# A change to a kernel

A Trainium2 kernel in raw Bass for eight cores. Each change is traced through the code before it is run; then its result is given, and at the end why.

## The inputs

From the reference program:

~~~python
D_MODEL = 1024
BATCH = 8
SEQ = 2048
DEPTH = 1
DEC_BATCH = 4
DEC_SEQ = 4096
PAST_LEN = 128
N_MEM = 256
A_HEADS = 8
A_KV_HEADS = 2
A_GROUP = A_HEADS // A_KV_HEADS
A_HEAD_DIM = 64
A_HALF_WIN = 128
B_GROUPS = ((128, 1), (512, 4), (2048, 16))
B_N_GROUPS = 3
B_HEADS_PER_GROUP = 4
B_HEAD_DIM = 128
M_HEADS = 4
M_HEAD_DIM = 128
N_BRANCH = 3
BRANCH_WIDTH = D_MODEL // 2
D_FF = 4 * D_MODEL
EPS = 1e-6
NEG_INF = -1e30
A_Q_W = A_HEADS * A_HEAD_DIM
A_KV_W = A_KV_HEADS * A_HEAD_DIM
B_W = B_N_GROUPS * B_HEADS_PER_GROUP * B_HEAD_DIM
M_Q_W = M_HEADS * M_HEAD_DIM
GATE_W = N_BRANCH * D_MODEL
PROJ_WIDTHS = (A_Q_W, A_KV_W, A_KV_W, B_W, B_W, B_W, M_Q_W, GATE_W)
IN_WIDTH = A_Q_W + 2 * A_KV_W + 3 * B_W + M_Q_W + GATE_W
kernel_name = 'hybrid_gated_parallel_encoder'
def setup_inputs(seed: int = 0) -> dict:
    key = jax.random.key(seed)
    ks = jax.random.split(key, 24)
    f32 = jnp.float32
    def nrm(k, shape, scale):
        return jax.random.normal(k, shape, f32) * scale
    def gain(k, shape):
        return 1.0 + 0.05 * jax.random.normal(k, shape, f32)
    return {
        'x_prompt': nrm(ks[0], (BATCH, SEQ, D_MODEL), 1.0),
        'x_sample': nrm(ks[1], (DEC_BATCH, DEC_SEQ, D_MODEL), 1.0),
        'mem_prompt': nrm(ks[2], (BATCH, N_MEM, D_MODEL), 1.0),
        'mem_sample': nrm(ks[3], (DEC_BATCH, N_MEM, D_MODEL), 1.0),
        'g_mix': gain(ks[4], (DEPTH, D_MODEL)),
        'g_mem': gain(ks[5], (DEPTH, D_MODEL)),
        'w_in': nrm(ks[6], (DEPTH, D_MODEL, IN_WIDTH), D_MODEL ** -0.5),
        'b_gate': nrm(ks[7], (DEPTH, N_BRANCH, D_MODEL), 0.1),
        'w_mem_kv': nrm(ks[8], (DEPTH, D_MODEL, 2 * M_HEADS * M_HEAD_DIM), D_MODEL ** -0.5),
        'gq_a': gain(ks[9], (DEPTH, A_HEAD_DIM)),
        'gk_a': gain(ks[10], (DEPTH, A_HEAD_DIM)),
        'sink_a': nrm(ks[11], (DEPTH, A_HEADS), 0.5),
        'gq_b': gain(ks[12], (DEPTH, B_HEAD_DIM)),
        'gk_b': gain(ks[13], (DEPTH, B_HEAD_DIM)),
        'gq_m': gain(ks[14], (DEPTH, M_HEAD_DIM)),
        'gk_m': gain(ks[15], (DEPTH, M_HEAD_DIM)),
        'w_branch': nrm(ks[16], (DEPTH, N_BRANCH, BRANCH_WIDTH, D_MODEL), BRANCH_WIDTH ** -0.5),
        'w_out': nrm(ks[17], (DEPTH, D_MODEL, D_MODEL), D_MODEL ** -0.5),
        'g_mlp': gain(ks[18], (DEPTH, D_MODEL)),
        'w_up': nrm(ks[19], (DEPTH, D_MODEL, D_FF), D_MODEL ** -0.5),
        'w_down': nrm(ks[20], (DEPTH, D_FF, D_MODEL), D_FF ** -0.5),
    }
~~~

## The kernel

This version passes the check below. Parts that the changes do not touch are left out, as marked.

~~~python
import numpy as np
import ml_dtypes
from collections import namedtuple
from contextlib import ExitStack
import concourse.bass as bass
import concourse.mybir as mybir
from concourse.bass_utils import run_bass_kernel_spmd
F32 = mybir.dt.float32
BF16 = mybir.dt.bfloat16
AF = mybir.ActivationFunctionType
ALU = mybir.AluOpType
NPBF = ml_dtypes.bfloat16
NT = 4096
D = 1024
NMEM = 512
EPS = 1e-6
TT = 512
NTT = NT // TT
QTA = 256
B_DIL = (1, 4, 16)
C_QA, C_KA, C_VA, C_QB, C_KB, C_VB, C_QM, C_GT = 0, 512, 640, 768, 2304, 3840, 5376, 5888
P_GMIX, P_GMEM, P_GMLP, P_BG, P_GQA, P_GKA, P_GQB, P_GKB, P_GQM, P_GKM, P_SINK, P_HALFB, P_SINKE, P_EDGE, P_N = \
    0, 8, 16, 24, 48, 49, 50, 51, 52, 53, 54, 62, 86, 94, 98
SHIFT_A = 8.0
SHIFT_B = 11.5
SC_A = 0.125
SC_B = float(128 ** -0.5)
# ... lines 28 to 35 left out
NE = 2
NGOB = 5
RB = 3
# ... lines 39 to 44 stand in the diff
        self.eng = eng
        self.passed = {}
    def wait_ge(self, sem, value):
        if value > self.passed.get(id(sem), 0):
            self.eng.wait_ge(sem, value)
            self.passed[id(sem)] = value
# ... lines 51 to 55 left out
    def put(self, kind, *key):
        self.count[kind] = self.count.get(kind, 0) + 1
        self.no[(kind,) + key] = self.count[kind]
        self.items.append((kind,) + key)
class Pump:
    def __init__(self, work, steps):
        self.work, self.rate, self.due, self.i = work, len(work) / steps, 0.0, 0
    def step(self):
        out = []
        self.due += self.rate
        while self.i < len(self.work) and self.i + 0.5 <= self.due:
            out.append(self.work[self.i])
            self.i += 1
        return out
    def rest(self):
        out = self.work[self.i:]
        self.i = len(self.work)
        return out
def weight_tables():
    w = {"kv": ("in", C_KA, 256, 0), "qa": ("in", C_QA, 512, 1), "kb0": ("in", C_KB, 512, 2),
         "mk": ("mem", 0, 512, 0), "mv": ("mem", 512, 512, 1), "qb0": ("in", C_QB, 512, 2),
# ... lines 77 to 81 left out
    following, before, nth, newest = {}, {}, {}, {}
    for name in w:
        slot = w[name][3]
        if slot in newest:
            following[newest[slot]] = name
            before[name] = newest[slot]
        nth[name] = nth[newest[slot]] + 1 if slot in newest else 1
        newest[slot] = name
    return w, following, before, nth
def feature_units():
    units, after = [], {}
    def feat(t, w, wcol, gcol, hd, arr, c, dil=1, row=0):
# ... lines 94 to 118 stand in the diff
        units.append(U("mv", 0, s, "mv", 0, 0, 0, None, 0, 1, 0))
    row = 0
    for name, arr, g, gcol in (("qb0", "QB", 0, P_GQB), ("qm", "QM", 0, P_GQM), ("kb1", "KB", 1, P_GKB),
                               ("qb1", "QB", 1, P_GQB), ("kb2", "KB", 2, P_GKB), ("qb2", "QB", 2, P_GQB)):
        for c in range(4):
            for t in range(NTT):
                feat(t, name, 128 * c, gcol, 128, arr, 4 * g + c, B_DIL[g], row)
            if B_DIL[g] > 1:
                row += 1
    return units, after
# ... lines 129 to 181 left out
def build_program():
    nc = bass.Bass("TRN2", target_bir_lowering=False)
    dt_in = lambda n, s, d=F32: nc.dram_tensor(n, s, d, kind="ExternalInput").ap()
    dt_s = lambda n, s, d=BF16: nc.dram_tensor(n, s, d, kind="Internal").ap()
# ... lines 186 to 189 left out
    w_br_d = dt_in("w_branch", [1536, D])
    w_out_d = dt_in("w_out", [D, D])
    w_up_d = dt_in("w_up", [D, 4096])
    w_dn_d = dt_in("w_down", [4096, D])
    par_d = dt_in("params", [128, P_N])
    ident_d = dt_in("ident", [128, 128], BF16)
    wa_d = dt_in("wa_tab", [128, 8, 384], BF16)
    we_d = dt_in("we_tab", [128, 4, 8, 128], BF16)
# ... lines 198 to 201 left out
    QA = dt_s("sQA", [4, 128, NT])
    KA = dt_s("sKA", [128, NT])
# ... lines 204 to 207 left out
    VB = dt_s("sVB", [3, NT, 512])
    OT = dt_s("sOT", [NTT, 128, 12, TT])
    RD = dt_s("sRD", [NTT, 4, TT], F32)
    H2T = dt_s("sH2T", [NTT, 128, 4, 8 * 128])
    WU = dt_s("sWU", [D, 4096])
    WBR = dt_s("sWBR", [1536, D])
    WOUT = dt_s("sWOUT", [D, D])
    WD = dt_s("sWD", [4096, D])
    with ExitStack() as es:
# ... lines 217 to 231 left out
        def sems(name, count):
            return [sem("%s%d" % (name, i)) for i in range(count)]
        bank = [es.enter_context(nc.psum_tensor("p_b%d" % i, [128, 512], F32)) for i in range(8)]
# ... lines 235 to 240 left out
        wt = ring("wt", 3, [128, 8, 512], BF16, 66, 8)
        MKT = place("MKT", [128, 4, NMEM], BF16, 90)
        MV = place("MV", [128, 4, 512], BF16, 94)
        VA2 = place("VA2", [128, 32, 2, 192], BF16, 98)
# ... lines 245 to 251 left out
        xn = ring("xn", 2, [128, D], BF16, 194, 2)
# ... lines 253 to 260 left out
        KAr = place("KAr", [128, 2, NT], BF16, 154)
        WAt = place("WAt", [128, 8, 384], BF16, 170)
        WEt = place("WEt", [128, 4, 8, 128], BF16, 176)
        qtz = ring("qtz", 2, [128, 4, 2, QTA], BF16, 184, 4)
# ... lines 265 to 267 left out
        Dacc = place("Dacc", [128, 2048], F32, 122)
# ... lines 269 to 273 left out
        rB = place("rB", [128, 512], F32, 152)
# ... lines 275 to 298 left out
        put, no, count = plan.put, plan.no, plan.count
        W, following, preceding, nth = weight_tables()
        units, after = feature_units()
# ... lines 302 to 316 left out
        mem_end = max(i for i, u in enumerate(units) if u.kind == "mv")
# ... lines 318 to 329 left out
        def fill_g(f):
# ... lines 331 to 344 left out
            if k < 3 and c == 3 and t == NTT - 1:
                final_use["g%d" % k] = fill_no[f]
                put("wload", following["g%d" % k])
            gate_late.append(len(gates) - 1)
# ... lines 349 to 360 stand in the diff
            put("xn", j)
            put("xtr", j)
        for j in range(4, 8):
            put("xload", j)
        put("wload", "kb0")
        for ui in range(nu):
            put("proj", ui)
            put("first", ui)
            if final_use[units[ui].w] == ui and units[ui].w in following:
                put("wload", following[units[ui].w])
            if ui >= 2:
                put("rest", ui - 2)
            if ui >= 1:
                for e in after.get(ui - 1, []):
# ... lines 375 to 384 stand in the diff
        steps = []
        groups = [0]
# ... lines 387 to 390 left out
        nqt = NT // QTA
        for qt in range(nqt):
            if 1 <= qt and qt + 1 < nqt:
                ahead.setdefault(len(a_steps) + 1, []).append(("qzload", qt + 1))
# ... lines 395 to 404 left out
        for qt in range(2):
# ... lines 406 to 412 left out
        for qt in range(NTT):
# ... lines 414 to 431 left out
        b_steps, starts, tiles = [], [], []
# ... lines 433 to 461 left out
        for q4 in range(4):
# ... lines 463 to 474 left out
        for si in range(RB, len(starts)):
            ahead.setdefault(starts[si - RB + 1] + 3, []).append(("bload", si))
        tile_first, tile_final = {}, {}
        for i, it in enumerate(b_steps):
            tile_first.setdefault(it["ti"], n_am + i)
            tile_final[it["ti"]] = n_am + i
        g_work = [("g", k, c, t) for k in range(4) for c in range(4) for t in range(NTT)]
        for t in range(NTT):
            for k in (4, 5):
                for c in range(4):
                    g_work.append(("g", k, c, t))
                    if k == 4 and c == 2 and 1 <= t <= 5:
# ... lines 487 to 493 stand in the diff
            fill_g(f)
        while gate_late:
# ... lines 496 to 501 left out
        n_m, n_rows = 8 * NTT, 4 * NTT
        made = [0]
        def merge_step():
            m = made[0]
            if m < n_m:
                if m + 4 < n_m:
                    put("grow", m + 4)
# ... lines 509 to 531 stand in the diff
            if j >= 1:
                put("h2tr", j - 1)
            merge_step()
            put("ystore3", j)
            if j >= 1:
                put("h2store", j - 1)
# ... lines 538 to 543 stand in the diff
            put("dnload", i)
        for t in range(NTT):
            for c in range(32):
# ... lines 547 to 552 left out
                if c == 3 and t + 1 < NTT:
# ... lines 554 to 564 left out
        for i, it in enumerate(steps):
# ... lines 566 to 587 left out
        def tile_parts(ti):
            kind, g, r, p0, S2 = tiles[ti]
# ... lines 590 to 602 left out
        for item in plan.items:
            seen[item[0]] = seen.get(item[0], 0) + 1
            if item[0] in ("bln", "bout"):
                posts_before[item], dposts_before[item] = seen["bpost"], seen["dpost"]
            elif item[0] == "xrs":
                for j in range(item[1], item[2]):
                    no_xrs[j] = no[item]
        s_par, s_ident, s_const, s_va1, s_half, s_sinke = (sem("s_" + n) for n in
# ... lines 611 to 616 stand in the diff
                                                                    ("proj", "sqa", "cp", "sqd", "va", "ss", "ln", "rs", "qk"))
        s_sst = sems("s_sst", NSST)
        s_stg = sems("s_stg", 2)
        s_late = sems("s_late", 3)
        s_kar, s_watab, s_zero = sem("s_kar"), sem("s_watab"), sem("s_zero")
        s_qz = sems("s_qz", 2)
        s_score, s_exp, s_maskd, s_maskp, s_pv = (sem("s_" + n) for n in ("score", "exp", "maskd", "maskp", "pv"))
        s_aln, s_ars, s_ao = sem("s_aln"), sem("s_ars"), sem("s_ao")
        s_oa = sems("s_oa", 2)
        s_fill, s_vcp, s_tanh, s_gate = (sem("s_" + n) for n in ("fill", "vcp", "tanh", "gate"))
        s_vst = sems("s_vst", 2)
        s_gob = sems("s_gob", NGOB)
        s_qm = sems("s_qm", 2)
        s_mln, s_mrs, s_mo = sem("s_mln"), sem("s_mrs"), sem("s_mo")
        s_om = sems("s_om", 2)
        s_btab = sem("s_btab")
        s_bq, s_bk, s_bv = sems("s_bq", RB), sems("s_bk", RB), sems("s_bv", RB)
        s_bn, s_bd, s_bln, s_bexp, s_rst, s_rb, s_bout = (sem("s_" + n) for n in
                                                          ("bn", "bd", "bln", "bexp", "rst", "rb", "bout"))
        s_ob = sem("s_ob")
        s_mw = sems("s_mw", 5)
        s_ot = sems("s_ot", 2)
        s_gr = sems("s_gr", NG)
        s_xr, s_y3, s_h2st = sems("s_xr", NXR), sems("s_y3", NXR), sems("s_h2st", NHS)
        s_y, s_yg, s_z1, s_z, s_wa, s_res, s_sq3, s_ln3, s_rs3, s_h2, s_h2tr, s_h2c = (sem("s_" + n) for n in
            ("y", "yg", "z1", "z", "wa", "res", "sq3", "ln3", "rs3", "h2", "h2tr", "h2c"))
        s_wup, s_wdn = sems("s_wup", 4), sems("s_wdn", 4)
        s_hl = sems("s_hl", 2)
        s_x4, s_yst = sems("s_x4", 4), sems("s_yst", 4)
# ... lines 646 to 667 left out
        def tensor_program():
# ... lines 669 to 673 left out
            def scores(i):
# ... lines 675 to 678 left out
                if kind == "A":
                    if it["part"] == 0 and it["c"] == 0:
                        q.wait_ge(s_kar, 64)
                        q.wait_ge(s_zero, 4)
# ... lines 683 to 690 left out
                if kind == "A":
                    kvh, c, k0 = it["c"] // 2, it["c"], 2 * it["qt"]
# ... lines 693 to 710 left out
                elif kind == "R":
                    i2, rr, S2 = it["ti"] % RB, it["rr"], it["S2"]
# ... lines 713 to 716 left out
                else:
                    i2, S2 = it["ti"] % RB, it["S2"]
                    q0 = 64 if S2 == 0 else 0
                    for rr in range(2):
                        for hh in range(4):
                            k0, c0 = 256 * rr + 128 * (1 - S2), 256 * rr + 64 * hh
# ... lines 723 to 726 left out
            def values(i):
# ... lines 728 to 734 left out
                if kind == "A":
# ... lines 736 to 741 left out
                    nb, kvh, k0 = bank[b], it["c"] // 2, 2 * it["qt"]
# ... lines 743 to 779 left out
                elif kind == "R":
                    rr, S2 = it["rr"], it["S2"]
# ... lines 782 to 784 left out
                else:
                    S2 = it["S2"]
                    q0 = 64 if S2 == 0 else 0
                    for rr, g in enumerate(it["gis"]):
                        for hh in range(4):
                            o, c0 = 128 * hh + q0, 256 * rr + 64 * hh
# ... lines 791 to 798 left out
            def denominators(ti):
                first, S2 = tile_first[ti], tiles[ti][4]
# ... lines 801 to 813 left out
                q0 = 64 if S2 == 0 else 0
                for rr in range(2):
                    for hh in range(4):
                        c0 = 256 * rr + 64 * hh
                        h = add(hh, 128 * rr + q0, 64, probs(first + 2)[:, c0:c0 + 64], False, True)
                return h
            for item in plan.items:
                kind, key = item[0], item[1:]
                if kind == "xtr":
# ... lines 823 to 830 left out
                    for kc in range(8):
                        h = pe.transpose(out=bank_t[b][:, kc, :], in_=xn[j % 2][:, kc * 128:(kc + 1) * 128],
                                         identity=ident[:])
                    h.then_inc(s_xtr, 1)
                    freed[b] = [(s_ht, j + 1)]
                elif kind == "proj":
                    ui, = key
                    u = units[ui]
# ... lines 839 to 855 stand in the diff
                    ui, = key
                    b = 5 + ui % 2
# ... lines 858 to 860 left out
                    pe.matmul(bank[b][:, :], lhsT=(ones128 if units[ui].hd == 128 else onesblk)[:], rhs=sqb[ui % NSQ][:],
# ... lines 862 to 867 left out
                elif kind == "fill":
# ... lines 869 to 873 left out
                    q.wait_ge(s_w[W[name][3]], 16 * nth[name])
                    free_bank(b)
                    for kc in range(8):
                        st = dict(start=kc == 0, stop=kc == 7)
# ... lines 878 to 944 left out
        def scalar_program():
# ... lines 946 to 950 left out
            for item in plan.items:
# ... lines 952 to 970 left out
                elif kind == "rest" and units[key[0]].kind == "f":
# ... lines 972 to 978 left out
                    act.activation(out=l[:], in_=l[:], func=AF.Exp, scale=-0.5).then_inc(s_rs, 1)
                elif kind == "score":
# ... lines 981 to 983 left out
                    scale, shift = (SC_A, -SHIFT_A) if it["kind"] == "A" else (SC_B, -SHIFT_B)
                    n = 256 * len(a_sides(it["qt"])) if it["kind"] == "A" and it["part"] == 2 else 512
                    q.wait_ge(s_score, i + 1)
# ... lines 987 to 995 left out
                    act.activation(out=out[:, 0:n], in_=S[:, 0:n], func=AF.Exp, scale=scale, bias=shift).then_inc(s_exp, 1)
                elif kind == "aln":
# ... lines 998 to 1008 left out
                    act.activation(out=r[:], in_=r[:], func=AF.Exp, scale=-1.0).then_inc(s_ars, 1)
                elif kind == "mln":
# ... lines 1011 to 1016 left out
                    act.activation(out=r[:], in_=bank[6 + gi % 2][:, :], func=AF.Ln).then_inc(s_mln, 1)
                    q.wait_ge(s_mln, m)
                    act.activation(out=r[:], in_=r[:], func=AF.Exp, scale=-1.0).then_inc(s_mrs, 1)
                elif kind == "fill" and key[0] in fill_g_no:
# ... lines 1021 to 1026 left out
                    if g <= 2:
                        q.wait_ge(s_om[0], 16 * (NTT // 2))
                    q.wait_ge(s_fill, n + 1)
                    act.activation(out=tgb[n % 2][:], in_=bank[n % 2][:, :], func=AF.Tanh, scale=0.5,
                                   bias=par[:, P_HALFB + j:P_HALFB + j + 1]).then_inc(s_tanh, 1)
                elif kind == "bln":
                    S2, q4 = key
                    n = no[item]
                    if n == 1:
# ... lines 1036 to 1044 stand in the diff
                    x = xr[j % NXR][:]
                    q.wait_ge(s_res, 2 * (j + 1))
                    q.wait_ge(s_sq3, j)
                    act.activation(out=sqj3[:], in_=x, func=AF.Square, accum_out=st3[:, 0, j:j + 1]).then_inc(s_sq3, 1)
                    q.wait_ge(s_sq3, j + 1)
                    act.activation(out=st3[:, 1, j:j + 1], in_=st3[:, 0, j:j + 1], func=AF.Ln, scale=1.0 / D,
                                   bias=EPS).then_inc(s_ln3, 1)
                    q.wait_ge(s_ln3, j + 1)
                    act.activation(out=st3[:, 2, j:j + 1], in_=st3[:, 1, j:j + 1], func=AF.Exp,
                                   scale=-0.5).then_inc(s_rs3, 1)
                    q.wait_ge(s_h2tr, max(j - 1, 0))
                    q.wait_ge(s_rs3, j + 1)
                    act.activation(out=h2[j % 2][:], in_=x, func=AF.Copy, scale=st3[:, 2, j:j + 1]).then_inc(s_h2, 1)
# ... lines 1058 to 1063 left out
        def vector_program():
# ... lines 1065 to 1073 left out
            for item in plan.items:
# ... lines 1075 to 1080 left out
                elif kind == "xtr":
# ... lines 1082 to 1087 left out
                    dve.tensor_tensor(out=dst, in0=bank_t[xtr_bank(j)],
                                      in1=par[:, gcol:gcol + 8].unsqueeze(2).to_broadcast([128, 8, 128]),
                                      op=ALU.mult).then_inc(s_ht, 1)
                elif kind == "first" and key[0] not in sq_a:
                    ui, = key
                    u = units[ui]
                    a = bank[ui % NA]
                    if u.kind == "f":
                        q.wait_ge(s_sqd, sq_d[ui] - 1)
                        q.wait_ge(s_proj, ui + 1)
                        dve.tensor_copy(out=cpb[:], in_=a[:, :]).then_inc(s_cp, 1)
                        q.wait_ge(s_ss, feats[max(ui - NSQ + 1, 0)])
                        q.wait_ge(s_cp, sq_d[ui])
# ... lines 1101 to 1108 stand in the diff
                elif kind == "rest" and units[key[0]].kind == "f":
                    ui, = key
                    u = units[ui]
# ... lines 1112 to 1122 left out
                        o_ap = stg[u.row % 2][:, :].rearrange("p (r pos) -> p r pos", r=u.dil)[:, :, u.t * npl:(u.t + 1) * npl]
                        a_ap = a_ap.rearrange("p (pl r) -> p r pl", r=u.dil)
                        l_ap = l_ap.rearrange("p (pl r) -> p r pl", r=u.dil)
# ... lines 1126 to 1132 stand in the diff
                        dve.memset(qtz[i][0:64, :, 1, :], 0.0).then_inc(s_zero, 1)
                        dve.memset(qtz[i][64:128, :, 0, :], 0.0).then_inc(s_zero, 1)
                elif kind == "score" and key[0] in mask_d:
# ... lines 1136 to 1138 left out
                    if it["kind"] == "A":
                        q.wait_ge(s_pv, probs_free(i))
                        q.wait_ge(s_watab, 32)
# ... lines 1142 to 1173 left out
                elif kind == "apost":
# ... lines 1175 to 1178 left out
                    dve.tensor_tensor(out=o[0:64, c, :], in0=nb[0:64, 0:QTA], in1=r[0:64, :], op=ALU.mult).then_inc(s_ao, 1)
# ... lines 1180 to 1208 left out
                elif kind == "bpost":
                    gi, first, d, hs, HB, nq, nat0, S2 = key
# ... lines 1211 to 1220 left out
                elif kind == "dpost":
                    ti, first = key
                    of, g, r, p0, S2 = tiles[ti]
# ... lines 1224 to 1240 left out
                elif kind == "bout":
                    S2, q4 = key
# ... lines 1243 to 1292 left out
        def gpsimd_program():
            pool, q = nc.gpsimd, Queue(nc.gpsimd)
            for item in plan.items:
                kind, key = item[0], item[1:]
                if kind == "wload":
                    name, = key
                    of, c0, n, slot = W[name]
                    if name in preceding:
# ... lines 1301 to 1328 stand in the diff
                    j, = key
                    q.wait_ge(s_xtr, j - 1)
                    q.wait_ge(s_xrs, no_xrs[j])
                    pool.tensor_scalar(out=xn[j % 2][:], in0=xt[j % NX][:], scalar1=stt[:, 2, j:j + 1], scalar2=1.0,
                                       op0=ALU.mult, op1=ALU.mult).then_inc(s_xnp, 1)
                elif kind == "score" and key[0] in mask_p:
# ... lines 1335 to 1345 left out
                    else:
                        v = P_[:, 0:512].rearrange("p (b q) -> p b q", b=2)
                        m = WSt[:, it["S2"], :, :].rearrange("p b q -> p (b q)").unsqueeze(1).to_broadcast([128, 2, 256])
                        pool.tensor_tensor(out=v, in0=v, in1=m, op=ALU.mult).then_inc(s_maskp, 1)
# ... lines 1350 to 1356 stand in the diff
                elif kind == "merge":
                    t, dc = key
                    m = 8 * t + dc
# ... lines 1360 to 1366 left out
        def sync_program():
            sp, q = nc.sync, Queue(nc.sync)
# ... lines 1369 to 1374 stand in the diff
                Ls = NT // d
                if ti < RB:
                    q.wait_ge(s_pv, n_a)
                else:
                    q.wait_ge(s_score, tile_final[ti - RB] + 1)
                if kind == "R":
                    for rr in range(2):
                        c0 = (r + rr) * 256 + S2 * 128
                        sp.dma_start(out=qtb[i2][:, :, 128 * rr:128 * rr + 128],
                                     in_=QB[8:12, :, c0:c0 + 128].rearrange("c p t -> p c t")).then_inc(s_bq[i2], 16)
# ... lines 1385 to 1389 left out
                    for kc in range(2):
                        src = VB[2, 2048 * kc:2048 * (kc + 1), :].rearrange("(a rr) c -> a rr c", rr=16)[:, r:r + 2, :]
                        sp.dma_start(out=vsl[i2][:, 2 * kc:2 * kc + 2, :], in_=src).then_inc(s_bv[i2], 16)
# ... lines 1393 to 1403 left out
                sp.dma_start(out=qtb[i2][:], in_=KQ(QB, p0, p0 + 256)).then_inc(s_bq[i2], 16)
                for k0, k1, c0 in kparts:
                    sp.dma_start(out=ksl[i2][:, :, c0:c0 + k1 - k0], in_=KQ(KB, k0, k1)).then_inc(s_bk[i2], 16)
# ... lines 1407 to 1413 left out
                for k0, k1, a0, kc in vparts:
                    sp.dma_start(out=vsl[i2][a0:a0 + 64, kc, :], in_=rows(k0, k1)).then_inc(s_bv[i2], 16)
            for item in plan.items:
                kind, key = item[0], item[1:]
                if kind == "xload":
                    j, = key
                    src = x_d[j * 128:(j + 1) * 128, :] if j < 32 else mem_d[(j - 32) * 128:(j - 31) * 128, :]
                    if j >= NX:
                        if j == NX:
                            q.wait_ge(s_xnd, 1)
# ... lines 1424 to 1430 stand in the diff
                    u = units[ui]
                    dest = {"KA": KA, "QA": QA[u.c % 4], "KB": KB[u.c], "QB": QB[u.c], "QM": QM[u.c % 4], "MK": None}[u.arr]
                    if u.arr == "MK":
                        continue
                    if u.dil == 1:
                        k = sst_no[ui]
                        q.wait_ge(s_qk, f_no[ui])
                        sp.dma_start(out=dest[:, u.t * TT:(u.t + 1) * TT], in_=sst[k % NSST][:]).then_inc(s_sst[k % NSST], 16)
                    elif u.t == NTT - 1:
                        q.wait_ge(s_qk, f_no[ui])
                        sp.dma_start(out=dest, in_=stg[u.row % 2][:]).then_inc(s_stg[u.row % 2], 16)
                elif kind == "aload":
# ... lines 1443 to 1464 stand in the diff
                    q.wait_ge(s_ao, 2 * (gi + 1))
                    sp.dma_start(out=OT[qt // 2, :, 0:4, c0:c0 + QTA], in_=oA[qt % 2][:]).then_inc(s_oa[qt % 2], 16)
                elif kind == "qmload":
# ... lines 1468 to 1472 left out
                    else:
                        q.wait_ge(s_score, n_a + 8 * (qt - 1))
                    sp.dma_start(out=qtm[i][:], in_=QM[0:4, :, qt * TT:(qt + 1) * TT].rearrange("c p t -> p c t")
                                 ).then_inc(s_qm[i], 16)
                elif kind == "mstore":
                    qt, gi = key
                    q.wait_ge(s_mo, 4 * (qt + 1))
                    sp.dma_start(out=OT[qt, :, 8:12, :], in_=oM[qt % 2][:]).then_inc(s_om[qt % 2], 16)
# ... lines 1481 to 1486 left out
                elif kind == "btabs":
                    q.wait_ge(s_score, n_a)
                    sp.dma_start(out=WOt[:], in_=wo_d[:, :, :]).then_inc(s_btab, 16)
                    sp.dma_start(out=WSt[:], in_=ws_d[:, :, :, :]).then_inc(s_btab, 16)
                    sp.dma_start(out=WBt[:], in_=wb_d[:, :, :]).then_inc(s_btab, 16)
                elif kind == "bload":
                    b_load(key[0])
                elif kind == "gstore":
# ... lines 1495 to 1497 left out
                    br, dc = divmod(4 * k + c, 8)
                    sp.dma_start(out=GT[t, dc, :, br, :], in_=gob[g % NGOB][:]).then_inc(s_gob[g % NGOB], 16)
# ... lines 1500 to 1506 stand in the diff
                    if n == 1:
# ... lines 1508 to 1514 stand in the diff
                    q.wait_ge(s_bout, no[item])
                    sp.dma_start(out=OT[4 * S2 + q4, :, 4:8, :], in_=OTb[:]).then_inc(s_ob, 16)
                elif kind == "oload":
# ... lines 1518 to 1523 left out
                    ring_landed(q, s_om, NTT)
                    q.wait_ge(s_ob, 16 * (t + 1))
                    q.wait_ge(s_yg, max(24 * (t - 1), 0))
                    sp.dma_start(out=oT[t % 2][:], in_=OT[t]).then_inc(s_ot[t % 2], 16)
                elif kind == "grow":
# ... lines 1529 to 1536 left out
                    sp.dma_start(out=gr[m % NG][:], in_=GT[t, dc]).then_inc(s_gr[m % NG], 16)
                elif kind == "xrow":
# ... lines 1539 to 1542 left out
                    sp.dma_start(out=xr[j % NXR][:], in_=x_d[128 * j:128 * (j + 1), :]).then_inc(s_xr[j % NXR], 16)
                elif kind == "ystore3":
                    j, = key
                    q.wait_ge(s_res, 2 * (j + 1))
                    sp.dma_start(out=y_d[128 * j:128 * (j + 1), :], in_=xr[j % NXR][:]).then_inc(s_y3[j % NXR], 16)
                elif kind == "h2store":
                    j, = key
                    q.wait_ge(s_h2c, j + 1)
                    sp.dma_start(out=H2T[j // 4, :, j % 4, :], in_=h2s[j % NHS][:].rearrange("p c t -> p (c t)")
# ... lines 1552 to 1558 stand in the diff
                                 in_=WU[:, 1024 * i:1024 * (i + 1)].rearrange("(kc p) n -> p kc n", p=128)
# ... lines 1560 to 1566 stand in the diff
                                 ).then_inc(s_wdn[i], 16)
                elif kind == "hload":
                    t, = key
# ... lines 1570 to 1577 left out
                    sp.dma_start(out=h2Tt[t % 2][:].rearrange("p s c t -> p s (c t)"), in_=H2T[t]).then_inc(s_hl[t % 2], 16)
                elif kind == "x4load":
# ... lines 1580 to 1585 left out
                    sp.dma_start(out=x4[:, s, :], in_=y_d[128 * j:128 * (j + 1), :]).then_inc(s_x4[s], 16)
                elif kind == "ystore":
# ... lines 1588 to 1590 left out
                    sp.dma_start(out=y_d[128 * j:128 * (j + 1), :], in_=x4[:, s, :]).then_inc(s_yst[s], 16)
# ... lines 1592 to 1687 left out
~~~

## The check

Each version is built for the chip and then run in the instruction-level simulator with its race detector on. The run must end, and the outputs must be finite and agree with the reference within bounds. A version can fail by a data race, a semaphore race, a deadlock, NaN or inf, wrong values, a read of memory that it has not written, or a refusal by the build. The simulator fills memory that was never written with NaN and refuses most reads of bytes that still belong to an earlier tile. The race detector takes semaphore waits and drains, with what follows from them, as order. Queue order serves between TensorE's matmuls and transposes, except in the row-tile case below; on another engine it does not order a compute instruction's write after an earlier compute instruction's read, whatever the distance. It also counts as data races, when nothing orders them, two engines on one PSUM bank and 32-partition quadrant, reads included; two matmuls from different row tiles of one tiling mode into one bank and quadrant; and two Pool instructions in which different Q7 cores both read or both write the same 16 partitions, the cores being counted from each operand's start partition. A wait on an engine's compute instruction covers its earlier compute instructions. Most reads of SBUF or PSUM bytes last written under another tensor's name are refused, padding included.

## Change 1, to the kernel above

~~~diff
--- before.py
+++ after.py
@@ -39,6 +39,7 @@
 NG = 5
 NXR = 4
 NHS = 3
+W_HALVES = ("qa", "kb0")
 U = namedtuple("U", "kind t s w wcol gcol hd arr c dil row")
 class Queue:
     def __init__(self, eng):
@@ -94,25 +95,21 @@
         units.append(U("f", t, 0, w, wcol, gcol, hd, arr, c, dil, row))
     for t in range(NTT):
         n0 = len(units)
-        if t > 0:
-            feat(t, "kv", 0, P_GKA, 64, "KA", 0)
-        for s in range(4):
-            units.append(U("va", t, s, "kv", 0, 0, 0, None, 0, 1, 0))
-        if t == 0:
-            feat(t, "kv", 0, P_GKA, 64, "KA", 0)
+        units.append(U("va", t, 0, "kv", 0, 0, 0, None, 0, 1, 0))
+        feat(t, "kv", 0, P_GKA, 64, "KA", 0)
         for c in range(4):
             feat(t, "qa", 128 * c, P_GQA, 64, "QA", c)
         for c in range(4):
             feat(t, "kb0", 128 * c, P_GKB, 128, "KB", c)
         js = list(range(4 * t + 4, 4 * t + 8))
         for i, j in enumerate(js):
-            after.setdefault(n0 + i, []).append(("xsq", j))
-            after.setdefault(n0 + 5 + i, []).append(("xn", j))
-            after.setdefault(n0 + 7 + i, []).append(("xtr", j))
-        after.setdefault(n0 + 4, []).append(("xrs", js[0], js[-1] + 1))
-        if t + 1 < NTT:
-            for j in js:
-                after.setdefault(n0 + 8, []).append(("xload", j + 4))
+            after.setdefault(n0 + i // 2, []).append(("xsq", j))
+            after.setdefault(n0 + 2 * i + 1, []).append(("xn", j))
+            after.setdefault(n0 + 2 * i + 2, []).append(("xtr", j))
+            if i % 2 == 1:
+                after[n0 + i // 2].append(("xrs", js[i - 1], js[i] + 1))
+            if t + 1 < NTT:
+                after.setdefault(n0 + 2 * i + 2, []).append(("xload", j + 4))
     for hh in range(4):
         feat(0, "mk", 128 * hh, P_GKM, 128, "MK", hh)
     for s in range(4):
@@ -349,12 +346,12 @@
             while len(gate_late) > 2:
                 put("gstore", gate_late.pop(0))
         v_work = [("v", g, t, s) for g in (2, 1, 0) for t in range(NTT) for s in range(4)]
-        late_p = {108 + 14 * i: i for i in range(13)}
-        late_a = {4 + 22 * i: 13 + i for i in range(8)}
+        late_p = {130 + 6 * i: i for i in range(24)}
+        late_a = {4 + 10 * i: 24 + i for i in range(18)}
         for j in range(4):
             put("xload", j)
-        for name in ("kv", "qa"):
-            put("wload", name)
+        put("wload", "kv")
+        put("wload", "qa")
         for j in range(4):
             put("xsq", j)
             put("xrs", j, j + 1)
@@ -375,10 +372,10 @@
                     put(*e)
             if ui in late_p:
                 put("late", late_p[ui], "P", ui)
-            if ui == mem_end + 8:
-                put("aload")
-                put("qzload", 0)
-                put("qzload", 1)
+            if ui == mem_end + 1:
+                put("zero")
+            if 0 <= ui - mem_end - 4 < 48 and (ui - mem_end - 4) % 6 == 0:
+                put("aload", (ui - mem_end - 4) // 6)
         for k in range(2):
             fill_v(v_work[k])
             put("rest", nu - 2 + k)
@@ -487,7 +484,7 @@
                         g_work.append(("w", t - 1))
             if t == 6:
                 g_work.append(("o",))
-        g_pump = Pump(g_work, len(b_steps) - 4)
+        g_pump = Pump(g_work, len(b_steps) + 1)
         steps += b_steps
         attention_order(plan, b_steps, 2, ahead, g_pump, fill_g)
         for f in g_pump.rest():
@@ -509,23 +506,19 @@
                 put("merge", m // 8, m % 8)
                 if m % 8 == 7 and m // 8 + 2 < NTT:
                     put("oload", m // 8 + 2)
-                if m % 8 == 7 and m // 8 >= 2 and m // 8 - 2 < 4:
-                    put("upload", m // 8 - 2)
+                if m % 8 == 7 and 3 <= m // 8 < 7:
+                    put("upload", m // 8 - 3)
                 made[0] += 1
         put("bln", 1, 0)
         put("rstore", 1, 0)
         for m in range(10):
             merge_step()
-            if m % 2 == 0:
-                q4 = m // 2
-                if q4 >= 1:
-                    put("bout", 1, q4 - 1)
-                    put("bstore", 1, q4 - 1)
-                if q4 < 4:
-                    put("rload", 1, q4)
-                if q4 < 3:
-                    put("bln", 1, q4 + 1)
-                    put("rstore", 1, q4 + 1)
+            if m == 0:
+                put("rload", 1, 0)
+            if m == 9:
+                put("bout", 1, 0)
+                put("bstore", 1, 0)
+                put("rload", 1, 1)
         for j in range(n_rows):
             t, s = divmod(j, 4)
             put("wout", t, s)
@@ -538,6 +531,12 @@
             merge_step()
             if j >= 1 and j + 3 < n_rows:
                 put("xrow", j + 3)
+            if j in (1, 3, 5):
+                q4 = (j + 1) // 2
+                put("bout", 1, q4)
+                put("bstore", 1, q4)
+                if q4 < 3:
+                    put("rload", 1, q4 + 1)
             if j == 4 * NTT - 5:
                 put("hload", 0)
         for i in range(4):
@@ -611,6 +610,7 @@
                                                            ("par", "ident", "const", "va1", "half", "sinke"))
         s_xt = sems("s_xt", NX)
         s_w = sems("s_w", 3)
+        s_wh = sems("s_wh", 2)
         s_xsq, s_xln, s_xrs, s_xnd, s_xnp, s_xtr, s_ht = (sem("s_" + n) for n in
                                                           ("xsq", "xln", "xrs", "xnd", "xnp", "xtr", "ht"))
         s_proj, s_sqa, s_cp, s_sqd, s_va, s_ss, s_ln, s_rs, s_qk = (sem("s_" + n) for n in
@@ -839,17 +839,25 @@
                     b = ui % NA
                     mem = u.arr == "MK" or u.kind == "mv"
                     src, w = (mhT if mem else hT[u.t]), wt[W[u.w][3]]
-                    q.wait_ge(s_w[W[u.w][3]], 16 * nth[u.w])
-                    q.wait_ge(s_ht, 36 if mem else 4 * u.t + (u.s + 1 if u.kind == "va" else 4))
+                    if u.w in W_HALVES:
+                        q.wait_ge(s_wh[W_HALVES.index(u.w)], 16)
+                    if u.w not in W_HALVES or u.wcol >= 256:
+                        q.wait_ge(s_w[W[u.w][3]], 16 * nth[u.w])
+                    if u.kind != "va":
+                        q.wait_ge(s_ht, 36 if mem else 4 * u.t + 4)
                     free_bank(b)
-                    for kc in range(8):
-                        st = dict(start=kc == 0, stop=kc == 7)
-                        if u.kind == "f":
-                            h = pe.matmul(bank[b][:, :], lhsT=w[:, kc, u.wcol:u.wcol + 128], rhs=src[:, kc, :], **st)
-                        else:
-                            c0, n = (128, 128) if u.kind == "va" else (0, 512)
-                            h = pe.matmul(bank[b][:, 0:n], lhsT=src[:, kc, 128 * u.s:128 * u.s + 128],
-                                          rhs=w[:, kc, c0:c0 + n], **st)
+                    for s in range(4 if u.kind == "va" else 1):
+                        if u.kind == "va":
+                            q.wait_ge(s_ht, 4 * u.t + s + 1)
+                        for kc in range(8):
+                            st = dict(start=kc == 0, stop=kc == 7)
+                            if u.kind == "f":
+                                h = pe.matmul(bank[b][:, :], lhsT=w[:, kc, u.wcol:u.wcol + 128], rhs=src[:, kc, :], **st)
+                            elif u.kind == "va":
+                                h = pe.matmul(bank[b][:, 128 * s:128 * s + 128], lhsT=src[:, kc, 128 * s:128 * s + 128],
+                                              rhs=w[:, kc, 128:256], **st)
+                            else:
+                                h = pe.matmul(bank[b][:, :], lhsT=src[:, kc, 128 * u.s:128 * u.s + 128], rhs=w[:, kc, :], **st)
                     h.then_inc(s_proj, 1)
                     freed[b] = [(s_qk, f_no[ui])] if u.kind == "f" else [(s_va, v_no[ui])]
                 elif kind == "rest" and units[key[0]].kind == "f":
@@ -1036,9 +1044,11 @@
                         q.wait_ge(s_om[1], 16 * (NTT // 2))
                     q.wait_ge(s_rst, 16 * (n - 1))
                     q.wait_ge(s_bd, dposts_before[item])
-                    act.activation(out=rB[:], in_=Dacc[:, q4 * 512:(q4 + 1) * 512], func=AF.Ln).then_inc(s_bln, 1)
+                    d = Dacc[:, q4 * 512:(q4 + 1) * 512] if S2 == 0 else Dacc[:]
+                    r = rB[:] if S2 == 0 else Dacc[:]
+                    act.activation(out=r, in_=d, func=AF.Ln).then_inc(s_bln, 1)
                     q.wait_ge(s_bln, n)
-                    act.activation(out=rB[:], in_=rB[:], func=AF.Exp, scale=-1.0).then_inc(s_bexp, 1)
+                    act.activation(out=r, in_=r, func=AF.Exp, scale=-1.0).then_inc(s_bexp, 1)
                 elif kind == "wout":
                     t, s = key
                     j = 4 * t + s
@@ -1101,8 +1111,8 @@
                         dve.tensor_tensor(out=sqb[ui % NSQ][:], in0=cpb[:], in1=cpb[:], op=ALU.mult).then_inc(s_sqd, 1)
                     elif u.kind == "va":
                         q.wait_ge(s_proj, ui + 1)
-                        dve.tensor_copy(out=VA2[:, 4 * u.t + u.s, :, 64:128],
-                                        in_=a[:, 0:128].rearrange("p (k c) -> p k c", k=2)).then_inc(s_va, 1)
+                        dve.tensor_copy(out=VA2[:, 4 * u.t:4 * u.t + 4, :, 64:128],
+                                        in_=a[:, :].rearrange("p (s k c) -> p s k c", s=4, k=2)).then_inc(s_va, 1)
                     else:
                         q.wait_ge(s_proj, ui + 1)
                         dve.tensor_copy(out=MV[:, u.s, :], in_=a[:, :]).then_inc(s_va, 1)
@@ -1126,7 +1136,7 @@
                     q.wait_ge(s_rs, f_no[ui])
                     dve.scalar_tensor_tensor(out=o_ap, in0=a_ap, scalar=par[:, u.gcol:u.gcol + 1], in1=l_ap, op0=ALU.mult,
                                              op1=ALU.mult).then_inc(s_qk, 1)
-                elif kind == "aload":
+                elif kind == "zero":
                     q.wait_ge(s_ht, 36)
                     q.wait_ge(s_proj, mem_end + 1)
                     for i in range(2):
@@ -1301,28 +1311,33 @@
                         p = preceding[name]
                         q.wait_ge(s_fill if p[0] == "g" or p[:2] == "vb" else s_proj, final_use[p] + 1)
                     elif name == "qa":
-                        q.wait_ge(s_xt[3], 16)
+                        q.wait_ge(s_xt[1], 16)
                     src = (w_in_d if of == "in" else w_mkv_d)[:, c0:c0 + n].rearrange("(kc p) c -> p kc c", p=128)
-                    pool.dma_start(out=wt[slot][:, :, 0:n], in_=src).then_inc(s_w[slot], 16)
+                    if name in W_HALVES:
+                        pool.dma_start(out=wt[slot][:, :, 0:256], in_=src[:, :, 0:256]
+                                       ).then_inc(s_wh[W_HALVES.index(name)], 16)
+                        pool.dma_start(out=wt[slot][:, :, 256:512], in_=src[:, :, 256:512]).then_inc(s_w[slot], 16)
+                    else:
+                        pool.dma_start(out=wt[slot][:, :, 0:n], in_=src).then_inc(s_w[slot], 16)
                 elif kind == "late":
                     i, of, at = key
                     if of == "P":
                         q.wait_ge(s_proj, at + 1)
                     else:
                         q.wait_ge(s_score, at)
-                    if i < 8:
-                        pool.dma_start(out=WU[128 * i:128 * (i + 1), :], in_=w_up_d[128 * i:128 * (i + 1), :]
-                                       ).then_inc(s_late[0], 16)
-                    elif i < 11:
-                        r0 = 512 * (i - 8)
-                        pool.dma_start(out=WBR[r0:r0 + 512, :], in_=w_br_d[r0:r0 + 512, :]).then_inc(s_late[1], 16)
-                    elif i < 13:
-                        r0 = 512 * (i - 11)
-                        pool.dma_start(out=WOUT[r0:r0 + 512, :], in_=w_out_d[r0:r0 + 512, :]).then_inc(s_late[1], 16)
-                    else:
-                        r0 = 512 * (i - 13)
-                        pool.dma_start(out=WD[r0:r0 + 512, :], in_=w_dn_d[r0:r0 + 512, :]).then_inc(s_late[2], 16)
-                elif kind == "aload":
+                    if i < 16:
+                        r0 = 64 * i
+                        pool.dma_start(out=WU[r0:r0 + 64, :], in_=w_up_d[r0:r0 + 64, :]).then_inc(s_late[0], 16)
+                    elif i < 22:
+                        r0 = 256 * (i - 16)
+                        pool.dma_start(out=WBR[r0:r0 + 256, :], in_=w_br_d[r0:r0 + 256, :]).then_inc(s_late[1], 16)
+                    elif i < 26:
+                        r0 = 256 * (i - 22)
+                        pool.dma_start(out=WOUT[r0:r0 + 256, :], in_=w_out_d[r0:r0 + 256, :]).then_inc(s_late[1], 16)
+                    else:
+                        r0 = 256 * (i - 26)
+                        pool.dma_start(out=WD[r0:r0 + 256, :], in_=w_dn_d[r0:r0 + 256, :]).then_inc(s_late[2], 16)
+                elif kind == "zero":
                     pool.memset(VA2[:, :, :, 0:64], 1.0).then_inc(s_va1, 1)
                     pool.memset(VA2[:, :, :, 128:192], 1.0).then_inc(s_va1, 1)
                 elif kind == "xn" and key[0] >= 1:
@@ -1350,7 +1365,7 @@
                 elif kind == "mwload":
                     i, = key
                     dst, k, src = (wbr[i], i, WBR) if i < 3 else (wout[i - 3], i - 3, WOUT)
-                    q.wait_ge(s_late[1], 80)
+                    q.wait_ge(s_late[1], 160)
                     q.wait_ge(s_fill, merge_w[i])
                     pool.dma_start(out=dst[:], in_=src[512 * k:512 * (k + 1), :].rearrange("(kc p) n -> p kc n", p=128)
                                    ).then_inc(s_mw[i], 16)
@@ -1369,6 +1384,15 @@
             sp.dma_start(out=par[:, 0:P_HALFB], in_=par_d[:, 0:P_HALFB]).then_inc(s_par, 16)
             sp.dma_start(out=par[:, P_EDGE:P_EDGE + 4], in_=par_d[:, P_EDGE:P_EDGE + 4]).then_inc(s_par, 16)
             sp.dma_start(out=ident[:], in_=ident_d[:, :]).then_inc(s_ident, 16)
+            def qz_load(qt):
+                i, q0 = qt % 2, qt * QTA
+                q.wait_ge(s_zero, 4)
+                if qt >= 2:
+                    q.wait_ge(s_score, 12 * (qt - 1))
+                sp.dma_start(out=qtz[i][0:64, :, 0, :], in_=QA[0:4, 0:64, q0:q0 + QTA].rearrange("c p t -> p c t")
+                             ).then_inc(s_qz[i], 16)
+                sp.dma_start(out=qtz[i][64:128, :, 1, :], in_=QA[0:4, 64:128, q0:q0 + QTA].rearrange("c p t -> p c t")
+                             ).then_inc(s_qz[i], 16)
             def b_load(ti):
                 kind, g, r, p0, S2 = tiles[ti]
                 i2, d = ti % RB, B_DIL[g]
@@ -1424,7 +1448,7 @@
                         else:
                             q.wait_ge(s_xnp, j - NX)
                     elif j >= 4:
-                        q.wait_ge(s_xt[3], 16)
+                        q.wait_ge(s_wh[0] if j < 6 else s_w[1], 16)
                     sp.dma_start(out=xt[j % NX][:], in_=src).then_inc(s_xt[j % NX], 16)
                 elif kind == "rest" and units[key[0]].kind == "f":
                     ui, = key
@@ -1443,22 +1467,19 @@
                     ring_landed(q, s_sst, a_stores)
                     q.wait_ge(s_xnp, n_xn)
                     q.wait_ge(s_proj, mem_end + 1)
-                    for kvh in range(2):
-                        for hf in range(2):
-                            sp.dma_start(out=KAr[64 * hf:64 * hf + 64, kvh, :], in_=KA[64 * kvh:64 * kvh + 64, :]
-                                         ).then_inc(s_kar, 16)
-                    sp.dma_start(out=WAt[:], in_=wa_d[:, :, :]).then_inc(s_watab, 16)
-                    sp.dma_start(out=WEt[:], in_=we_d[:, :, :, :]).then_inc(s_watab, 16)
+                    i, = key
+                    if i < 4:
+                        kvh, hf = divmod(i, 2)
+                        sp.dma_start(out=KAr[64 * hf:64 * hf + 64, kvh, :], in_=KA[64 * kvh:64 * kvh + 64, :]
+                                     ).then_inc(s_kar, 16)
+                    elif i == 4:
+                        sp.dma_start(out=WAt[:], in_=wa_d[:, :, :]).then_inc(s_watab, 16)
+                    elif i == 5:
+                        sp.dma_start(out=WEt[:], in_=we_d[:, :, :, :]).then_inc(s_watab, 16)
+                    else:
+                        qz_load(i - 6)
                 elif kind == "qzload":
-                    qt, = key
-                    i, q0 = qt % 2, qt * QTA
-                    q.wait_ge(s_zero, 4)
-                    if qt >= 2:
-                        q.wait_ge(s_score, 12 * (qt - 1))
-                    sp.dma_start(out=qtz[i][0:64, :, 0, :], in_=QA[0:4, 0:64, q0:q0 + QTA].rearrange("c p t -> p c t")
-                                 ).then_inc(s_qz[i], 16)
-                    sp.dma_start(out=qtz[i][64:128, :, 1, :], in_=QA[0:4, 64:128, q0:q0 + QTA].rearrange("c p t -> p c t")
-                                 ).then_inc(s_qz[i], 16)
+                    qz_load(key[0])
                 elif kind == "astore":
                     qt, gi = key
                     c0 = qt % 2 * QTA
@@ -1500,7 +1521,11 @@
                 elif kind == "rstore":
                     S2, q4 = key
                     q.wait_ge(s_bexp, no[item])
-                    sp.dma_start(out=RD[4 * S2 + q4], in_=rB[0:128:32, :]).then_inc(s_rst, 16)
+                    if S2 == 0:
+                        sp.dma_start(out=RD[q4], in_=rB[0:128:32, :]).then_inc(s_rst, 16)
+                    else:
+                        sp.dma_start(out=RD[4:8].rearrange("t h q -> h t q"),
+                                     in_=Dacc[0:128:32, :].rearrange("h (t q) -> h t q", t=4)).then_inc(s_rst, 16)
                 elif kind == "rload":
                     S2, q4 = key
                     n = no[item]
@@ -1508,7 +1533,7 @@
                         q.wait_ge(s_mo, 4 * NTT)
                         q.wait_ge(s_score, n_am)
                     q.wait_ge(s_bout, n - 1)
-                    q.wait_ge(s_rst, 16 * n)
+                    q.wait_ge(s_rst, 16 * min(n, 5))
                     sp.dma_start(out=Rb[:], in_=RD[4 * S2 + q4:4 * S2 + q4 + 1].to_broadcast([128, 4, TT])).then_inc(s_rb, 16)
                 elif kind == "bstore":
                     S2, q4 = key
@@ -1552,7 +1577,7 @@
                                  ).then_inc(s_h2st[j % NHS], 16)
                 elif kind == "upload":
                     i, = key
-                    q.wait_ge(s_late[0], 128)
+                    q.wait_ge(s_late[0], 256)
                     q.wait_ge(s_ob, 16 * NTT)
                     ring_landed(q, s_gob, len(gates))
                     sp.dma_start(out=wup[:, :, 1024 * i:1024 * (i + 1)],
@@ -1560,7 +1585,7 @@
                                  ).then_inc(s_wup[i], 16)
                 elif kind == "dnload":
                     i, = key
-                    q.wait_ge(s_late[2], 128)
+                    q.wait_ge(s_late[2], 256)
                     q.wait_ge(s_wa, 64)
                     sp.dma_start(out=wdn[:, 8 * i:8 * (i + 1), :],
                                  in_=WD[1024 * i:1024 * (i + 1), :].rearrange("(c p) n -> p c n", p=128)
~~~

### Trace

1. Hunks in order.
 - `W_HALVES` is added.
 - `feature_units`: one `va` unit per t instead of four, and the `after` events are respread.
 - `late_p`/`late_a` change to 24+18 pieces. `aload` is split in eight, with a new `zero` item.
 - `g_pump` gets a slower rate.
 - `upload` moves one t later. The second-half `bln`/`rstore` become one, and `bout(1,1..3)` move to j = 1, 3, 5.
 - `s_wh` (2 semaphores) is added.
 - `proj`: half waits, and four column groups in one bank for `va`.
 - `bln` works in place on `Dacc`; the `va` copy is 512 wide; memsets hang on `zero`.
 - `wload` has two DMAs for `qa` and `kb0`; `late` sizes change; `s_late[1]` goes to 160.
 - sync: `qz_load`, `xload` waits, `aload(i)`, `rstore`, `rload`, `upload` 256, `dnload` 256.

2. Unit numbers. Each t now makes 1+1+4+4 = 10 units, so t = 0 is 0..9 and t = 7 is 70..79. `mk` is 80..83, `mv` is 84..87, `mem_end` = 87, and 6·32 = 192 more give nu = 280. `late_p` keys run 130..268, below 280. `aload` is put at ui = 91, 97, ..., 133 with i = 0..7, and `zero` at 88. All are reached.

3. The `after` order, first trip n0 = 0, js = 4..7.
 - Key 0: xsq4, xsq5, xrs(4,6).
 - Key 1: xn4, xsq6, xsq7, xrs(6,8).
 - Key 2: xtr4, xload8. Key 3: xn5. Key 4: xtr5, xload9. Key 8: xtr7, xload11.

 Does any `xn` come before its statistics? xn4 follows xrs(4,6), and `q.wait_ge(s_xrs, no_xrs[j])` counts it. In the last trip, n0 = 70, xtr35 has key 78 and is put at ui 79, ahead of unit 80, which waits for `s_ht` 36. A middle trip, t = 3 (n0 = 30, js 16..19), has xload20 after xtr16, so its wait on an earlier `s_xnp` points backwards in the plan.

4. Could the start-up waits form a cycle? `wload qa` on Pool waits `s_xt[1]` ≥ 16, and xload1 is issued before it. sp's xload4 waits `s_wh[0]`, which comes from the first `qa` DMA; xload6 waits `s_w[1]`, from the second. Both were issued earlier in the plan. A later increment of `s_w[1]` needs the last `qa` projection, hence loads issued by sp after this wait, so no other increment can meet it.

5. Half weights. A unit with `wcol` 0 or 128 waits `s_wh` 16 and reads columns 0..255. One with 256 or 384 also waits `s_w`. The two DMAs write disjoint columns, and each semaphore has one DMA in flight. `nth` is 1 for both names, so 16 is right. The next load of the slot waits `s_proj` past the final use, which follows both waits on TensorE.

6. The `va` unit puts four groups in `bank[b]`, columns 128s..128s+127, each with `start=kc == 0`. Does the second start destroy the first group? The Trainium skill's PSUM page says that such a matmul clears the bits of the whole bank, not the data, and that harm comes to groups still open. Group s ends at kc = 7 before s+1 begins. The last matmul increments `s_proj`, and matmuls complete in order, so the copy sees all 512 columns. The copy has 4·2·64 elements on both sides and lands at `VA2[:, 4t:4t+4, :, 64:128]`, with one PSUM input. The per-s wait `4 * u.t + s + 1` covers each 128 columns of `hT`. `s_va` totals fall from 36 to 12; the bank release uses `v_no[ui]`, and other consumers are left out.

7. `zero` and `aload`. DVE clears `qtz` after `s_ht` 36 and `s_proj` 88, the same waits as before. The Pool memsets of `VA2` have no wait, but touch columns 0:64 and 128:192 while DVE writes 64:128. `aload` 0..3 give `s_kar` 64, 4 and 5 give `s_watab` 32, and 6 and 7 call `qz_load(0)` and `qz_load(1)`, which wait `s_zero` 4. Each `aload` repeats the waits on `s_sst`, `s_xnp` and `s_proj`. By ui 91 `rest` has been put to 89, so all KA and QA stores (units up to 79) were issued by sp. The definition of `a_stores` is left out.

8. Late copies.
 - WU: 16·64 = 1024 rows, `s_late[0]` 256.
 - WBR: 6·256 = 1536, and WOUT: 4·256 = 1024, so `s_late[1]` = 160.
 - WD: 16·256 = 4096, 256.

 Index 24 and 25 (WOUT) move into the attention phase, before `mwload`, which waits 160. The last `late_a` key is 174, and `12 * (qt - 1)` implies about 192 A steps. The counts agree.

9. Second-half denominators. `bln(1,0)` is the fifth: `s_rst` 64, `s_bln` 5, `s_bexp` 5. Its `dposts_before` counts every `dpost` placed earlier, and all B steps precede it, so reading all 2048 columns is ordered. Exp waits `s_bln`. `rstore` waits `s_bexp` 5 and writes [4 heads, 4, 512] from partitions 0, 32, 64, 96 to `RD[4:8]` as h t q, matching `rload`'s `RD[4 * S2 + q4]`. `rload` n = 5..8 waits `16 * min(n, 5)` = 80, and 5 stores make exactly 80.

10. Does moving `bout` create a cycle? rload(1,0) follows merge step 0, bout(1,0) follows step 9, and rload(1,1) follows its bstore. At j = 1, 3, 5 each `bout` has its `rload` earlier in the plan, and the last trip asks for none. Two merge steps per printed row give m = 10+2j and 11+2j. upload(0) is put at m = 31, j = 10, and waits `s_ob` 128; the eighth bstore is put at j = 5. oload(4), put at m = 23 (j = 6), needs 80, available from step 9; oload(5), at m = 31, needs 96, from j = 1. No wait points forward.

11. Does a phase-3 buffer overwrite `Dacc`, `Rb` or `OTb` now that the last two live until j = 5? `upload` covers its region through `s_ob` 128, which follows every `bout`, hence every `rload` and the `rstore`. The placements of `xr`, `h2` and `h2s` are left out, so an overlap there cannot be shown. `oT` and `wbr` are filled during the B steps, so they already live beside `Dacc`.

12. `g_pump` with `len(b_steps) + 1` leaves at most a few items, which `g_pump.rest()` puts before the merge. Two more semaphores keep the visible total under the 256 on the core, of which some are reserved.

13. Weighing. No printed line shows a fault. The riskiest new access is the in-place use of `Dacc` with its later store, closed by `q.wait_ge(s_bd, dposts_before[item])` before it and `q.wait_ge(s_rst, 16 * min(n, 5))` after it. The remaining risk is an unseen overlay beside the delayed `bout`, which would be a data race. The forecast is a pass.

Verdict before the run: it passes the check (chance of passing: 75 in 100).

### Result

The version passed the check. It also gave the right result on a Trainium2 chip.

## Why change 1 passed

A near version failed with a semaphore race:

~~~text
SemaphoreRace: SP (I-192) waits for semaphore $115 s_w1 >= 16, which can be met by Pool (I-2024) (incremented it to 16) and also by Pool (I-2025) (incremented it to 32): on hardware the wait may pass after either.
~~~

From that version to this one:

~~~diff
--- before.py
+++ after.py
@@ -87,5 +87,5 @@
             following[newest[slot]] = name
             before[name] = newest[slot]
-        nth[name] = (nth[newest[slot]] if slot in newest else 0) + (2 if name in W_HALVES else 1)
+        nth[name] = nth[newest[slot]] + 1 if slot in newest else 1
         newest[slot] = name
     return w, following, before, nth
@@ -611,4 +611,5 @@
         s_xt = sems("s_xt", NX)
         s_w = sems("s_w", 3)
+        s_wh = sems("s_wh", 2)
         s_xsq, s_xln, s_xrs, s_xnd, s_xnp, s_xtr, s_ht = (sem("s_" + n) for n in
                                                           ("xsq", "xln", "xrs", "xnd", "xnp", "xtr", "ht"))
@@ -839,5 +840,8 @@
                     mem = u.arr == "MK" or u.kind == "mv"
                     src, w = (mhT if mem else hT[u.t]), wt[W[u.w][3]]
-                    q.wait_ge(s_w[W[u.w][3]], 16 * (nth[u.w] - (u.w in W_HALVES and u.wcol < 256)))
+                    if u.w in W_HALVES:
+                        q.wait_ge(s_wh[W_HALVES.index(u.w)], 16)
+                    if u.w not in W_HALVES or u.wcol >= 256:
+                        q.wait_ge(s_w[W[u.w][3]], 16 * nth[u.w])
                     if u.kind != "va":
                         q.wait_ge(s_ht, 36 if mem else 4 * u.t + 4)
@@ -1311,5 +1315,6 @@
                     src = (w_in_d if of == "in" else w_mkv_d)[:, c0:c0 + n].rearrange("(kc p) c -> p kc c", p=128)
                     if name in W_HALVES:
-                        pool.dma_start(out=wt[slot][:, :, 0:256], in_=src[:, :, 0:256]).then_inc(s_w[slot], 16)
+                        pool.dma_start(out=wt[slot][:, :, 0:256], in_=src[:, :, 0:256]
+                                       ).then_inc(s_wh[W_HALVES.index(name)], 16)
                         pool.dma_start(out=wt[slot][:, :, 256:512], in_=src[:, :, 256:512]).then_inc(s_w[slot], 16)
                     else:
@@ -1444,5 +1449,5 @@
                             q.wait_ge(s_xnp, j - NX)
                     elif j >= 4:
-                        q.wait_ge(s_w[1], 16 if j < 6 else 32)
+                        q.wait_ge(s_wh[0] if j < 6 else s_w[1], 16)
                     sp.dma_start(out=xt[j % NX][:], in_=src).then_inc(s_xt[j % NX], 16)
                 elif kind == "rest" and units[key[0]].kind == "f":
~~~

The weakest place is the split load of "qa" and "kb0". Each wload now issues two Pool DMAs back to back, and consumers want the first half early.

The near version gave both halves `s_w[slot]` and waited for the intermediate count, as in `q.wait_ge(s_w[1], 16 if j < 6 else 32)`. Its message names that pair: the SP wait for s_w1 >= 16 can be met by Pool I-2024 or by Pool I-2025. The same scheme let a TensorE unit with `wcol < 256` wait for 16; that pair is not in the message. The SP wait only paces xload 4 and 5, so the TensorE wait is where unlanded weights could have been read (not run).

The deciding rule is in the message, and the Trainium skill's DMA page agrees: with two DMAs in flight on one semaphore, completions of the later can fill the count for the earlier.

Here the first half goes to `s_wh[W_HALVES.index(name)]`, which gets one increment of 16 for each name. `s_w[slot]` gets 16 from the second half alone, which fits `nth` = 1. The next load of slot 1 waits on `s_proj` past qa's last projection. That needs rows whose xload SP issues after its s_w1 wait, so no later increment can meet the wait.

The trace in hindsight. The forecast was right. Steps 4 and 5 decided it: "each semaphore has one DMA in flight", and no later `s_w[1]` increment can arrive before the SP wait.

One detail in step 7 is false: "all KA and QA stores (units up to 79)". At t = 7 unit 70 is va, 71 is KA, 72..75 are QA and 76..79 are KB, so the last such unit is 75. Rests up to 89 cover it either way.

Step 7 left `a_stores` open, step 6 the other `s_va` consumers, and step 11 the overlays beside the delayed `bout`. All three rested on left-out lines; the result settles them for the simulated run, and the chip's right result is one separate observation. Step 9's fifth `bln` also relied on unprinted first-half items.

To carry over. When one load is split into two DMAs in flight together and a consumer waits for the first part, check that each part has its own semaphore, and that every later load on either semaphore is ordered after the wait or after the completion of the load that the wait counts.
